# A change to a kernel

A Trainium2 kernel in raw Bass for eight cores. Each change is traced through the code before it is run; then its result is given, and at the end why.

## The inputs

From the reference program:

~~~python
D_MODEL = 2048
BATCH = 1
SEQ = 512
DEPTH = 1
D_RNN = 2048
RNN_BLOCKS = 16
RNN_BLOCK = D_RNN // RNN_BLOCKS
RNN_CONV = 4
LRU_C = 8.0
D_CONV = 2048
CONF_WIDTH = 31
MEM_LEN = 256
XA_HEADS = 4
XA_HEAD_DIM = D_MODEL // XA_HEADS
N_KEYS = 128
N_EXPERTS = N_KEYS * N_KEYS
PEER_HEADS = 8
PEER_KEY_DIM = 128
PEER_HALF = PEER_KEY_DIM // 2
PEER_TOPK = 16
PEER_HK = PEER_HEADS * PEER_TOPK
PEER_TOKEN_BLOCK = 128
DN_ALPHA = (2 * DEPTH) ** 0.25
DN_BETA = (8 * DEPTH) ** -0.25
LN_EPS = 1e-5
IN_WIDTH = 2 * D_RNN + 2 * D_CONV + 2 * D_MODEL
IN_SPLITS = (D_RNN, 2 * D_RNN, 2 * D_RNN + D_CONV, 2 * D_RNN + 2 * D_CONV, 2 * D_RNN + 2 * D_CONV + D_MODEL)
kernel_name = 'hybrid_rglru_conformer_peer_deepnorm'
~~~

The reference program's inputs, by name, type and shape, before any split over the cores:

~~~text
x: float32 [1, 512, 2048]
mem: float32 [1, 256, 2048]
w_in: float32 [1, 2048, 12288]
b_in: float32 [1, 12288]
rnn_conv_w: float32 [1, 4, 2048]
rnn_conv_b: float32 [1, 2048]
rnn_w_a: float32 [1, 16, 128, 128]
rnn_b_a: float32 [1, 2048]
rnn_w_x: float32 [1, 16, 128, 128]
rnn_b_x: float32 [1, 2048]
rnn_lambda: float32 [1, 2048]
w_rnn_out: float32 [1, 2048, 2048]
conf_dw_w: float32 [1, 31, 2048]
conf_dw_b: float32 [1, 2048]
conf_ln_g: float32 [1, 2048]
conf_ln_b: float32 [1, 2048]
w_conf_out: float32 [1, 2048, 2048]
b_conf_out: float32 [1, 2048]
w_mix_out: float32 [1, 2048, 2048]
ln1_g: float32 [1, 2048]
ln1_b: float32 [1, 2048]
xa_w_q: float32 [1, 2048, 2048]
xa_w_k: float32 [1, 2048, 2048]
xa_w_v: float32 [1, 2048, 2048]
xa_w_o: float32 [1, 2048, 2048]
ln2_g: float32 [1, 2048]
ln2_b: float32 [1, 2048]
peer_w_q: float32 [1, 2048, 1024]
peer_sub_keys: float32 [1, 2, 128, 64]
peer_u: float32 [1, 16384, 2048]
peer_v: float32 [1, 16384, 2048]
ln3_g: float32 [1, 2048]
ln3_b: float32 [1, 2048]
~~~

## The kernel

This version passes the check below. Parts that the changes do not touch are left out, as marked.

~~~python
from contextlib import ExitStack
import concourse.bass as bass
from concourse import mybir
F32 = mybir.dt.float32
F32R = mybir.dt.float32r
U32 = mybir.dt.uint32
ACT = mybir.ActivationFunctionType
ALU = mybir.AluOpType
AX_X = mybir.AxisListType.X
CORES = 8
P = 128
D = 2048
HALF = D // 2
SEQ = 512
OWN = SEQ // CORES
KC = D // P
HK = KC // 2
BANK = 512
M = 256
RNN_K, CONF_K = 4, 31
WIN = 96
HALO = WIN - OWN
HEADS, HD = 4, 512
HC = HD // P
PH, NK, TOPK, PKH = 8, 128, 16, 64
# ... lines 26 to 28 left out
GELU_C = 0.7978845608028654
GELU_A = 0.044715
COLS = {}
# ... lines 32 to 34 left out
    COLS[_name] = _n
    _n += _w
NCOLS = _n
IDENT, PAIRS, ONES, DIAG, STACK = range(5)
ROWS = ("b_cg", "b_ca", "b_grnn", "b_gconf", "b_out")
LN_ROWS = ("g1", "be1", "g2", "be2", "g3", "be3")
NLN = len(LN_ROWS)
SLOTS_ALL = 13
PARTS = PHH
QUADS = OWN // PARTS
QUAD = P // PARTS
# ... lines 46 to 53 stand in the diff
class Count:
    def __init__(self, sem, known):
        self.sem, self.known, self.values = sem, known, {}
    def mark(self, name):
        assert name not in self.values, name
        self.values[name] = len(self.values) + 1
        return 1
# ... lines 61 to 77 stand in the diff
LATER = [(n, k) for n in ("mix", "q") for k in range(KC)] + [("k", c) for c in HEAD_CHUNKS]
LATER += [(n, k) for n in ("v", "xo", "pq") for k in range(HK if n == "pq" else KC)]
def load_order():
    order = []
    for q, t in enumerate(FIRST):
        order += [("xw", q), t]
    order += [("xr", 0)]
    for c, tiles in enumerate(SLOTS):
        for i, t in enumerate(tiles):
            order.append(t)
# ... lines 88 to 90 left out
def program(nc, dram, known):
    top = ExitStack()
    counts = {}
    with top:
        def sb(name, shape, dt=F32, ctx=top):
            return ctx.enter_context(nc.sbuf_tensor(name, shape, dt))
        def sem(name):
            return top.enter_context(nc.semaphore(name))
        def count(name):
            counts[name] = Count(sem(name), known.get(name) if known else None)
            return counts[name]
        psum = top.enter_context(nc.psum_tensor("psum", [P, 8, BANK], F32))
        def pair(p):
            return psum[:, 2 * p:2 * p + 2, :].rearrange("p b n -> p (b n)")
        consts = sb("consts", [P, 5 * P])
        square = [consts[:, k * P:(k + 1) * P] for k in range(5)]
        vec = sb("vec", [P, NCOLS])
# ... lines 108 to 114 left out
        xres = sb("residual", [P, HALF])
        cwin = sb("conf_window", [P, KC * WIN])
        hown = sb("h_own", [P, HALF])
        actx = ExitStack()
        xc = sb("lru_conv", [P, SEQ], ctx=actx)
        r1 = {i: sb(f"conv{i}", [P, HALF], ctx=actx) for i in range(4)}
        xp = sb("lru_padded", [P, RNN_K - 1 + SEQ], ctx=actx)
        la, ix, av, tv, sq = (sb(f"lru_{n}", [P, SEQ], ctx=actx) for n in ("la", "ix", "a", "tanh", "root"))
        gw = sb("lru_gates", [P, 2 * GATES], ctx=actx)
        mask = sb("mask", [P, SEQ], ctx=actx)
# ... lines 125 to 160 left out
        t1, t2, gfm = tm
        sp = [cst[:, k * KC:(k + 1) * KC] for k in range(8)]
        *cst_sum, conf_mean, conf_sd = (cstat[:, k * OWN:(k + 1) * OWN] for k in range(4))
        cwq, keys = cwin[:, 0:HALF], cwin[:, HALF:HALF + 2 * NK]
        qk_tm = [t1, hown]
        cand, eq, junk = cwq, hown, [t1, t2]
# ... lines 167 to 175 stand in the diff
        def slots_of(name, k=0):
            v = vec[:, COLS[name] + k * KC:COLS[name] + (k + 1) * KC]
            return v.unsqueeze(2).to_broadcast([P, KC, OWN])
        def by_slot(v):
            return v.rearrange("p (s t) -> p s t", t=OWN)
        V, A, E, G = count("vector_done"), count("scalar_done"), count("tensor_done"), count("pool_done")
        tile_used = count("tile_used")
# ... lines 183 to 187 left out
        row_in = {n: sem(f"in_{n}") for n in ("b_cg0", "b_cg1", "b_ca0", "b_ca1") + ROWS[2:]}
# ... lines 189 to 192 left out
        before = {}
# ... lines 194 to 200 left out
        def tile(t):
            return ring[place[t]]
# ... lines 203 to 207 left out
        def load_row(eng, name, dst):
            if name[:-1] in row_names:
                src = dram["rows"][ROWS.index(name[:-1])]
                k = int(name[-1])
                for n, start, w in ((OWN, 0, BANK), (HALO, BANK, M)):
                    for b in range(P // n):
                        part = src[k * HALF + b * w:k * HALF + (b + 1) * w]
                        eng.dma_start(dst[b * n:(b + 1) * n, start:start + w], part.unsqueeze(0).to_broadcast([n, w]))\
                           .then_inc(row_in[name], 16)
                return
            src = dram["rows"][ROWS.index(name)]
            for k in range(2):
                eng.dma_start(dst[k * OWN:(k + 1) * OWN, :],
                              src[k * HALF:(k + 1) * HALF].unsqueeze(0).to_broadcast([OWN, HALF]))\
                   .then_inc(row_in[name], 16)
        with nc.Block() as block:
            @block.sync
            def _(sp):
                def load(t):
                    if t[0] == "xw":
                        sp.dma_start(x[:, t[1] * D:(t[1] + 1) * D], dram["xw"][t[1]]).then_inc(x_in[t[1]], 16)
                        return
                    if before[t] is not None:
                        sp.wait_ge(tile_used.sem, tile_used.at(before[t]))
                    n = dram[t[0]].shape[-1]
                    sp.dma_start(tile(t)[:, 0:n], dram[t[0]][t[1]]).then_inc(loaded[place[t]], 16)
                def load_gates(c):
                    i = c // GATE_PAIR
                    if i > 1:
# ... lines 237 to 243 stand in the diff
                        sp.dma_start(vec[:, :], dram["vecs"]).then_inc(vec_in, 16)
                        sp.dma_start(mask[:, :], dram["mask"].to_broadcast([P, SEQ])).then_inc(mask_in, 16)
                        sp.dma_start(consts[:, :], dram["consts"]).then_inc(const_in, 16)
                        load_gates(0)
                        load_gates(GATE_PAIR)
                    if t == ("rnn", KC - 1):
                        sp.wait_ge(tile_used.sem, tile_used.at(("xr", KC - 1)))
                        sp.dma_start(mem[:, :].rearrange("p (m n) -> p m n", m=2),
                                     dram["mem"].rearrange("(m p) n -> p m n", p=P)).then_inc(mem_in, 16)
# ... lines 253 to 260 stand in the diff
                        sp.dma_start(keys, dram["keys"]).then_inc(keys_in, 16)
                sp.wait_ge(A.sem, A.at("x2_hi"))
                sp.wait_ge(V.sem, V.at("x2_lo"))
                for part, src in enumerate((x2_hi, x2_lo)):
                    for k in range(2):
                        sp.dma_start(x_rows[part * OWN:(part + 1) * OWN, k * HALF:(k + 1) * HALF].bitcast(F32),
                                     src[k * OWN:(k + 1) * OWN, :].bitcast(F32)).then_inc(rows_moved, 16)
                for b in range(2):
                    sp.wait_ge(V.sem, V.at(f"ln3_x{b}"))
                    sp.dma_start(dram["out"][:, b * BANK:(b + 1) * BANK], xres[:, b * BANK:(b + 1) * BANK])\
                      .then_inc(out_sent, 16)
                sp.wait_ge(out_sent, 32)
            @block.gpsimd
# ... lines 274 to 293 stand in the diff
                for g in range(PARTS):
                    pool.memset(wide_e[g][:, :], 0.0).then_inc(G.sem, G.mark(f"wide_e{g}"))
                    pool.memset(wide_g[g][:, :], 0.0).then_inc(G.sem, G.mark(f"wide_g{g}"))
                pool.iota(iota_u[:, :], [[1, TOPK]], base=0, channel_multiplier=0).then_inc(G.sem, G.mark("iota"))
                for g in range(2 * OWN):
                    if g < OWN and g % QUADS == 0:
                        pool.wait_ge(V.sem, V.at(f"rows{g // QUADS}"))
                    if g < SLOTS_ALL:
                        pool.wait_ge(tile_used.sem, tile_used.at(last[g]))
                    else:
                        old = g - SLOTS_ALL
                        if old < OWN:
                            pool.wait_ge(V.sem, V.at(f"dot{old}_1"))
# ... lines 307 to 313 left out
            def _(pe):
                def square_tile(p, lhs, t, first, last, w=HALF):
# ... lines 316 to 321 left out
                    ins.then_inc(tile_used.sem, tile_used.mark(t))
                def window_tile(t):
# ... lines 324 to 335 left out
                    ins.then_inc(tile_used.sem, tile_used.mark(t))
                def transposes(name, src, p, halves_of=None):
                    for j in range(HK):
                        if halves_of and j % 4 == 0:
                            pe.wait_ge(V.sem, V.at(f"{halves_of}{j // 4}"))
                        ins = pe.transpose(psum[:, 2 * p + j // 4, (j % 4) * P:(j % 4 + 1) * P],
                                           src[:, j * P:(j + 1) * P], square[IDENT])
# ... lines 343 to 354 stand in the diff
                    pe.wait_ge(gw_in[c // GATE_PAIR % 2], 16 * (c // GATE_PAIR // 2 + 1))
                    pe.wait_ge(V.sem, V.at(f"conv{c}_{RNN_K - 1}"))
                    if c:
                        pe.wait_ge(A.sem, A.at(f"thi{c - 1}"))
                    for j in range(2):
                        start = (c % (2 * GATE_PAIR)) * 2 * P + j * P
                        ins = pe.matmul(psum[:, 2 + j, :], gw[:, start:start + P], xc[:, :], start=True, stop=True)
                    ins.then_inc(E.sem, E.mark(f"gates{c}"))
                def window_transposes(k):
                    pe.wait_ge(V.sem, V.at(f"c{k}"))
                    for to, start, matrix in ((win_own["cg"], 0, IDENT), (win_halo["cg"], BANK, DIAG)):
                        for j in range(to.shape[-1] // P):
                            ins = pe.matmul(to[:, j * P:(j + 1) * P], t2[:, start + j * P:start + (j + 1) * P],
                                            square[matrix], start=True, stop=True)
                    ins.then_inc(E.sem, E.mark(f"T_c{k}"))
                def conf_stat(i):
                    pe.wait_ge(V.sem, V.at(f"conf_sum{i}"))
                    pe.matmul(psum[:, 4 + i, 0:OWN], square[ONES], cst_sum[i], start=True, stop=True)\
                      .then_inc(E.sem, E.mark(f"conf_stat{i}"))
                def lru_out(k):
                    pe.wait_ge(V.sem, V.at("gconf"))
                    pe.wait_ge(V.sem, V.at("r_first" if k < HK else f"own{k}"))
                    square_tile(3, hown[:, at(k)], ("rnn", k), k == 0, k == KC - 1)
                for q, t in enumerate(FIRST):
                    pe.wait_ge(x_in[q], 16)
# ... lines 380 to 398 stand in the diff
                        if n in ("cg0", "ca0", "ca1"):
                            window_tile(t)
                        elif n == "cg1":
                            pe.wait_ge(A.sem, A.at("cwin0_1"))
                            window_tile(t)
                        elif n == "cfo":
                            pe.wait_ge(V.sem, V.at("conf_out"))
                            square_tile(2, r1[0][:, at(k)], t, k == 0, k == KC - 1)
                        elif n == "rnn":
                            lru_out(k)
                        else:
                            if n != "gr":
# ... lines 411 to 419 stand in the diff
                transposes("merged", t1, 2)
                pe.wait_ge(A.sem, A.at("merged_fm"))
                pe.wait_ge(V.sem, V.at("merged_fm"))
                def norm_row(n, i, p):
                    pe.wait_ge(ln_in, 32)
                    row = 2 * (n - 1) + i
                    for b in range(2):
                        ins = pe.matmul(psum[:, 2 * (p + i) + b, :], row_pick[:, row * P:(row + 1) * P],
# ... lines 428 to 436 left out
                for k in range(KC):
                    square_tile(3, t2[:, at(k)], ("mix", k), k == 0, k == KC - 1)
                    if k in (5, 7, 9, 11):
                        i = (k - 5) // 2
                        if i >= 2:
                            done = V if i % 2 else A
                            pe.wait_ge(done.sem, done.at(f"mem_t{i - 2}"))
# ... lines 444 to 588 left out
                for n in range(OWN):
# ... lines 590 to 597 left out
                    for k in range(2):
                        i = 2 * n + k
                        if i >= 3:
                            pe.wait_ge(V.sem, V.at(f"dot{(i - 3) // 2}_{(i - 3) % 2}"))
# ... lines 602 to 606 left out
                        ins.then_inc(E.sem, E.mark(f"row{n}_{k}"))
                pe.wait_ge(V.sem, V.at(f"dot{OWN - 1}_1"))
# ... lines 609 to 624 left out
            def _(act):
                def window_tanh(k):
                    act.wait_ge(V.sem, V.at(f"cg{k}"))
                    act.activation(t1[:, 0:BANK + M], t1[:, 0:BANK + M], ACT.Tanh, scale=0.5)\
                       .then_inc(A.sem, A.mark(f"th_c{k}"))
                def window_in(k):
                    act.wait_ge(E.sem, E.at(f"T_c{k}"))
                    for i, (n, src, w) in enumerate(((OWN, win_own["cg"], BANK), (HALO, win_halo["cg"], M))):
                        to = HALO if n == OWN else 0
                        win = cwin[:, :].rearrange("p (b j h t) -> p b j h t", b=P // n, h=2, t=WIN)
                        act.activation(win[:, :, :, k, to:to + n],
                                       src.rearrange("p (j b t) -> p b j t", b=P // n, t=n),
                                       ACT.Copy, scale=0.5).then_inc(A.sem, A.mark(f"cwin{k}_{i}"))
                def lru_first(c):
                    act.wait_ge(V.sem, V.at(f"xp{c}"))
                    if c:
                        act.wait_ge(V.sem, V.at(f"ix{c - 1}"))
                    act.activation(xc[:, :], xp[:, 0:SEQ], ACT.Identity, scale=col("rnn_w", c),
                                   bias=col("rnn_b", c)).then_inc(A.sem, A.mark(f"conv{c}_0"))
                def lru_second(c):
                    act.wait_ge(E.sem, E.at(f"gates{c}"))
                    if c:
                        act.wait_ge(V.sem, V.at(f"own{c - 1}"))
                    act.activation(la[:, :], psum[:, 2, :], ACT.Tanh, bias=half_b[:, c:c + 1], scale=0.5)\
                       .then_inc(A.sem, A.mark(f"thr{c}"))
                    act.activation(ix[:, :], psum[:, 3, :], ACT.Tanh, bias=half_b[:, KC + c:KC + c + 1], scale=0.5)\
                       .then_inc(A.sem, A.mark(f"thi{c}"))
                    act.wait_ge(V.sem, V.at(f"la{c}"))
                    act.activation(tv[:, :], la[:, :], ACT.Tanh, scale=decay[:, c:c + 1])\
                       .then_inc(A.sem, A.mark(f"tanh{c}"))
                    act.activation(sq[:, :], la[:, :], ACT.Exp, scale=decay[:, KC + c:KC + c + 1])\
                       .then_inc(A.sem, A.mark(f"a2{c}"))
                    act.activation(av[:, :], la[:, :], ACT.Exp, scale=decay[:, c:c + 1])\
                       .then_inc(A.sem, A.mark(f"a{c}"))
                    act.wait_ge(V.sem, V.at(f"m2{c}"))
                    act.activation(sq[:, :], sq[:, :], ACT.Sqrt, scale=-1.0).then_inc(A.sem, A.mark(f"root{c}"))
                def first_bank(name, dst, p, scale=1.0):
                    act.activation(dst[:, 0:BANK], psum[:, 2 * p, :], ACT.Copy, scale=scale)\
                       .then_inc(A.sem, A.mark(name))
                act.wait_ge(V.sem, V.at("sp_abs"))
                act.activation(sp[0], sp[1], ACT.Exp, scale=-1.0).then_inc(A.sem, A.mark("sp_exp"))
                act.wait_ge(V.sem, V.at("sp_w"))
# ... lines 667 to 708 stand in the diff
                           .then_inc(A.sem, A.mark("conf_sd"))
# ... lines 710 to 716 stand in the diff
                    act.wait_ge(V.sem, V.at(f"{name}_mean"))
                    act.activation(scratch, z, ACT.Square, bias=stat[:, 2:3], accum_out=stat[:, 1:2])\
                       .then_inc(A.sem, A.mark(f"{name}_sum1"))
# ... lines 720 to 722 left out
                for i in (0, 2):
                    act.wait_ge(E.sem, E.at(f"T_mem{i}"))
                    act.activation(mem_t[:, i * 4 * M:(i + 1) * 4 * M], pair(0), ACT.Copy)\
# ... lines 726 to 728 left out
                act.wait_ge(tile_used.sem, tile_used.at(("mix", KC - 1)))
                first_bank("x1_fm", t2, 0)
                act.wait_ge(tile_used.sem, tile_used.at(("q", KC - 1)))
# ... lines 732 to 734 left out
                def keys_out(j):
                    act.wait_ge(tile_used.sem, tile_used.at(("k", HEAD_CHUNKS[j * HC + HC - 1])))
# ... lines 737 to 752 left out
                def p_mem_in(g):
                    act.wait_ge(E.sem, E.at(f"pm{g}_0"))
                    act.activation(pm_t[:, g * D:g * D + HALF], pair(1), ACT.Copy).then_inc(A.sem, A.mark(f"pm{g}_0"))
# ... lines 756 to 768 left out
                act.wait_ge(tile_used.sem, tile_used.at(("v", HK - 1)))
# ... lines 770 to 774 left out
                act.wait_ge(tile_used.sem, tile_used.at(("xo", KC - 1)))
                first_bank("x2_fm", t2, 0)
                act.activation(x2_hi[:, :], xres[:, :], ACT.Copy).then_inc(A.sem, A.mark("x2_hi"))
# ... lines 778 to 780 left out
                act.wait_ge(tile_used.sem, tile_used.at(("pq", HK - 1)))
                act.activation(t1[:, P:BANK], psum[:, 3, P:], ACT.Copy).then_inc(A.sem, A.mark("pq_tm_others"))
# ... lines 783 to 788 left out
                for i in range(PARTS):
                    act.wait_ge(V.sem, V.at(f"arg{i}"))
                    g = slice(i * QUADS, (i + 1) * QUADS)
                    act.activation(poly[:, g], poly[:, g], ACT.Tanh, scale=GELU_C).then_inc(A.sem, A.mark(f"gelu{i}"))
                act.wait_ge(A.sem, A.at("root_table2"))
                act.activation(stat[:, 7:8], eps[:, :], ACT.Sqrt).then_inc(A.sem, A.mark("root_table3"))
                norm("ln3", 2, xres[:, :], t1[:, :])
            @block.vector
            def _(dve):
                def own(ins, name):
                    ins.then_inc(V.sem, V.mark(name))
                    dve.wait_ge(V.sem, V.at(name))
                def window_gate(k):
                    for n in ("b_cg", "b_ca"):
                        dve.wait_ge(row_in[f"{n}{k}"], 16 * (P // OWN + P // HALO))
# ... lines 804 to 810 stand in the diff
                           .then_inc(V.sem, V.mark(f"{n}{k}"))
                    dve.wait_ge(V.sem, V.at(f"ca{k}"))
                    dve.wait_ge(A.sem, A.at(f"th_c{k}"))
                    dve.scalar_tensor_tensor(t2[:, 0:BANK + M], t1[:, 0:BANK + M], 1.0, t2[:, 0:BANK + M], ALU.add, ALU.mult)\
                       .then_inc(V.sem, V.mark(f"c{k}"))
                def lru_first(c):
                    dve.wait_ge(tile_used.sem, tile_used.at(("xr", c)))
                    if c:
# ... lines 819 to 825 stand in the diff
                        if k == 1:
                            dve.wait_ge(V.sem, V.at(f"xp{c}"))
                            dve.wait_ge(A.sem, A.at(f"conv{c}_0"))
                        else:
                            dve.wait_ge(V.sem, V.at(f"conv{c}_{k - 1}"))
# ... lines 831 to 860 stand in the diff
                    if c < HK:
                        dve.tensor_copy(hown[:, at(c)], la[:, SEQ - OWN:]).then_inc(V.sem, V.mark(f"own{c}"))
                    else:
                        dve.scalar_tensor_tensor(hown[:, at(c)], la[:, SEQ - OWN:], 0.5, gfm[:, at(c)], ALU.mult, ALU.mult)\
                           .then_inc(V.sem, V.mark(f"own{c}"))
                def spread_t(v):
                    return v.unsqueeze(1).to_broadcast([P, KC, OWN])
                def second_bank(name, dst, p, scale=None):
                    if scale is None:
# ... lines 870 to 888 left out
                own(dve.tensor_tensor(lw, lw, a4, ALU.add), "sp_9")
                dve.tensor_scalar(decay[:, 0:KC], lw, -4.0, None, ALU.mult).then_inc(V.sem, V.mark("decay0"))
                dve.tensor_scalar(decay[:, KC:], lw, -8.0, None, ALU.mult).then_inc(V.sem, V.mark("decay1"))
# ... lines 892 to 954 stand in the diff
                        b = by_slot(r1[0][:, :])
# ... lines 956 to 961 stand in the diff
                dve.wait_ge(tile_used.sem, tile_used.at(("cfo", KC - 1)))
                dve.wait_ge(row_in["b_out"], 32)
                own(dve.scalar_tensor_tensor(cwq, pair(2), 0.5, cwq, ALU.mult, ALU.add), "y_conf")
# ... lines 965 to 971 stand in the diff
                dve.wait_ge(V.sem, V.at("gated_conf"))
                dve.tensor_tensor(t1[:, :], t1[:, :], cwq, ALU.add).then_inc(V.sem, V.mark("merged"))
                dve.wait_ge(E.sem, E.at("T_merged"))
                second_bank("merged_fm", t2, 2, 0.5)
                def norm(name, bank, rows_at):
# ... lines 977 to 986 left out
                    for b in range(2):
                        part = slice(b * BANK, (b + 1) * BANK)
# ... lines 989 to 993 left out
                for i in (1, 3):
                    dve.wait_ge(E.sem, E.at(f"T_mem{i}"))
                    dve.tensor_copy(mem_t[:, i * 4 * M:(i + 1) * 4 * M], pair(1)).then_inc(V.sem, V.mark(f"mem_t{i}"))
                dve.wait_ge(tile_used.sem, tile_used.at(("mix", KC - 1)))
# ... lines 998 to 1002 left out
                dve.wait_ge(tile_used.sem, tile_used.at(("q", KC - 1)))
# ... lines 1004 to 1006 left out
                def keys_out(j):
                    dve.wait_ge(tile_used.sem, tile_used.at(("k", HEAD_CHUNKS[j * HC + HC - 1])))
# ... lines 1009 to 1024 left out
                def p_mem_in(g):
                    dve.wait_ge(E.sem, E.at(f"pm{g}_1"))
                    dve.tensor_copy(pm_t[:, g * D + HALF:(g + 1) * D], pair(2)).then_inc(V.sem, V.mark(f"pm{g}_1"))
# ... lines 1028 to 1071 left out
                def pick_experts(g):
                    dve.wait_ge(E.sem, E.at(f"key_scores{g}"))
                    own16, place16 = s16[g], i16u[g]
                    first, second = (own16[:, k * TOPK:(k + 1) * TOPK] for k in range(2))
# ... lines 1076 to 1109 left out
                    part = slice(g * QUADS, (g + 1) * QUADS)
# ... lines 1111 to 1123 left out
                for t in range(OWN):
# ... lines 1125 to 1140 left out
                    if t % QUADS == QUADS - 1:
# ... lines 1142 to 1152 left out
                        for k in range(PARTS):
                            start, step = i * QUADS * OWN + k, OWN + PARTS
                            part = slice(k * QUAD, (k + 1) * QUAD)
# ... lines 1156 to 1162 left out
def kernel(**inputs):
# ... lines 1164 to 1179 left out
    def by_slot(v):
        return v.reshape(-1, 2, HK, P).transpose(3, 0, 2, 1).reshape(P, -1)
    w_xr, w_gr, w_ca, w_cg, w_grnn, w_gconf = (a["w_in"][0][:, i * D:(i + 1) * D] for i in range(6))
    b_xr, b_gr, b_ca, b_cg, b_grnn, b_gconf = (a["b_in"][0][i * D:(i + 1) * D] for i in range(6))
# ... lines 1184 to 1212 left out
    for n in range(CORES):
        window = x[n * OWN:n * OWN + SEQ]
# ... lines 1215 to 1222 left out
        own = window[-OWN:].reshape(OWN, 2, HALF).transpose(1, 0, 2).reshape(P, HALF)
# ... lines 1224 to 1226 left out
    def build(known):
        nc = bacc.Bacc("TRN2", target_bir_lowering=False, num_devices=CORES)
        dram = {n: nc.dram_tensor(f"d_{n}", v.shape, F32, kind="ExternalInput").ap() for n, v in maps[0].items()}
        dram["out"] = nc.dram_tensor("out", (P, HALF), F32, kind="ExternalOutput").ap()
        return nc, program(nc, dram, known)
    _, known = build(None)
    nc, _ = build(known)
# ... lines 1234 to 1236 left out
~~~

## The check

Each version is built for the chip and then run in the instruction-level simulator with its race detector on. The run must end, and the outputs must be finite and agree with the reference within bounds. A version can fail by a data race, a semaphore race, a deadlock, NaN or inf, wrong values, a read of memory that it has not written, or a refusal by the build. The simulator fills memory that was never written with NaN and refuses most reads of bytes that still belong to an earlier tile.

## Change 1, to the kernel above

~~~diff
--- before.py
+++ after.py
@@ -46,8 +46,8 @@
 GATE_PAIR = 2
 GATES = GATE_PAIR * 2 * P
 EARLY_DOTS = 8
-POOL_TAPS = 18
-TAP_SLOTS = {7: range(0, 4), 8: range(4, 7), 9: range(7, 10), 10: range(10, CONF_K - POOL_TAPS)}
+TAPS = [(h, k) for h in range(2) for k in range(CONF_K)]
+TAP_SLOTS = dict(zip(range(3, 11), (8, 8, 6, 9, 6, 8, 8, 9)))
 def at(c):
     start = (c % HK) * P + (c // HK) * OWN
     return slice(start, start + OWN)
@@ -61,17 +61,13 @@
     def at(self, name):
         return self.known[name] if self.known else 1
 def mixer_order():
-    window = [(n, k) for n in ("cg0", "ca0", "cg1", "ca1") for k in range(HK)]
-    others = [(n, k) for n in ("gr", "grnn", "gconf", "cfo", "rnn") for k in range(KC)]
-    early, cfo = 10, others.index(("cfo", 0))
-    others = others[:cfo] + others[cfo + KC:cfo + KC + early] + others[cfo:cfo + KC] + others[cfo + KC + early:]
-    first, window = window[:4], window[4:]
-    slots = []
-    for n_window, n_other in zip([4, 4, 4] + [4] * 4 + [0] * 9, [2, 2, 3, 3, 3, 3, 3, 6, 7, 6, 5, 5, 7, 7, 7, 6]):
-        tiles = [others[:n_other], window[:n_window]]
-        slots.append(tiles[1] + tiles[0] if len(slots) == 6 else tiles[0] + tiles[1])
-        others, window = others[n_other:], window[n_window:]
-    return first, slots, others
+    names = ("cg0", "ca0"), ("cg1", "ca1"), ("gr", "grnn", "gconf", "rnn", "cfo")
+    window0, window1, squares = ([(n, k) for n in part for k in range(KC if part is names[2] else HK)] for part in names)
+    gr, grnn, gconf, rnn, cfo = (squares[i * KC:(i + 1) * KC] for i in range(5))
+    early, late = rnn[:KC - 4], rnn[KC - 4:]
+    slots = [window0[4:10], window0[10:], gr[:4] + window1[:3], window1[3:10], window1[10:] + gr[4:5], gr[5:12], gr[12:],
+             grnn[:7], grnn[7:], gconf[:HK], gconf[HK:], early[:6], early[6:11], early[11:] + cfo[:4], cfo[4:10], cfo[10:]]
+    return window0[:4], slots, late
 FIRST, SLOTS, REST = mixer_order()
 HEAD_ORDER = (0, 2, 1, 3)
 HEAD_CHUNKS = [hd * HC + k for hd in HEAD_ORDER for k in range(HC)]
@@ -167,9 +163,7 @@
         pq_fm = gfm
         win_own = {"cg": psum[:, 4, :], "ca": psum[:, 5, :]}
         win_halo = {"cg": psum[:, 1, 0:M], "ca": psum[:, 1, M:2 * M]}
-        SECOND_BANK = 9
-        def xr_bank(c):
-            return psum[:, c % 2 if c >= SECOND_BANK else 0, :]
+        xr_bank = psum[:, 0, :]
         KEY_BANKS = (0, 1, 6, 0)
         def col(name, k=0):
             return vec[:, COLS[name] + k:COLS[name] + k + 1]
@@ -237,7 +231,7 @@
                         sp.wait_ge(E.sem, E.at(f"gates{c - GATE_PAIR - 1}"))
                     sp.dma_start(gw[:, (i % 2) * GATES:(i % 2 + 1) * GATES], dram["gates_w"][i]).then_inc(gw_in[i % 2], 16)
                 for t in order_a:
-                    if t[0] == "xr" and t[1] % GATE_PAIR == 1 and t[1] > GATE_PAIR:
+                    if t[0] == "xr" and t[1] % GATE_PAIR == 1 and t[1] > GATE_PAIR + 1:
                         load_gates(t[1] - 1)
                     load(t)
                     if t == ("xr", 0):
@@ -253,8 +247,8 @@
                         sp.dma_start(ln_rows[:, :], dram["ln_rows"]).then_inc(ln_in, 16)
                         sp.dma_start(row_pick[:, :], dram["ln_row_pick"]).then_inc(ln_in, 16)
                     if t == ("ca0", 0):
-                        load_row(sp, "b_cg0", r1[0])
-                        load_row(sp, "b_ca0", r1[1])
+                        load_row(sp, "b_cg0", r1[2])
+                        load_row(sp, "b_ca0", r1[3])
                 for t in order_b:
                     load(t)
                     if t == ("pq", 0):
@@ -274,20 +268,6 @@
             def _(pool):
                 pool.memset(eps[:, :], EPS).then_inc(G.sem, G.mark("eps"))
                 pool.memset(xp[:, 0:RNN_K - 1], 0.0).then_inc(G.sem, G.mark("pad"))
-                pool.wait_ge(A.sem, A.at("cwin1_1"))
-                pool.wait_ge(V.sem, V.at("c1"))
-                win = cwin[:, :].rearrange("p (s t) -> p s t", t=WIN)
-                for k in range(CONF_K - POOL_TAPS, CONF_K):
-                    first = k == CONF_K - POOL_TAPS
-                    dst = r1[2] if first else r1[3]
-                    if not first:
-                        pool.wait_ge(G.sem, G.at(f"add{k - 1}"))
-                    pool.tensor_tensor(by_slot(dst[:, :]), win[:, :, k + 2:k + 2 + OWN], slots_of("conf_w", k), ALU.mult)\
-                        .then_inc(G.sem, G.mark(f"add{k}" if first else f"tap{k}"))
-                    if not first:
-                        pool.wait_ge(G.sem, G.at(f"tap{k}"))
-                        pool.tensor_tensor(r1[2][:, :], r1[2][:, :], r1[3][:, :], ALU.add)\
-                            .then_inc(G.sem, G.mark(f"add{k}"))
                 pool.wait_ge(V.sem, V.at("o_tm"))
                 pool.wait_ge(A.sem, A.at("o_tm"))
                 pool.memset(spread[:, :], 0.0).then_inc(G.sem, G.mark("spread"))
@@ -343,12 +323,10 @@
                     ins.then_inc(E.sem, E.mark(f"T_{name}"))
                 def xr(c):
                     in_ring(pe, ("xr", c))
-                    if c == SECOND_BANK:
-                        pe.wait_ge(A.sem, A.at("cwin1_1"))
-                    elif c:
-                        pe.wait_ge(V.sem, V.at(f"xp{c - 1 if c < SECOND_BANK else c - 2}"))
+                    if c:
+                        pe.wait_ge(V.sem, V.at(f"xp{c - 1}"))
                     for k in range(KC):
-                        ins = pe.matmul(xr_bank(c), tile(("xr", c))[:, k * P:(k + 1) * P], x[:, k * SEQ:(k + 1) * SEQ],
+                        ins = pe.matmul(xr_bank, tile(("xr", c))[:, k * P:(k + 1) * P], x[:, k * SEQ:(k + 1) * SEQ],
                                         start=k == 0, stop=k == KC - 1)
                     ins.then_inc(tile_used.sem, tile_used.mark(("xr", c)))
                 def lru_gates(c):
@@ -380,19 +358,20 @@
                     window_tile(t)
                 for c in range(KC):
                     xr(c)
-                    if c:
-                        lru_gates(c - 1)
-                    if c == 3:
+                    if c == 2:
                         pe.wait_ge(const_in, 16)
                         window_transposes(0)
-                    if c == 6:
+                    if c == 5:
+                        window_transposes(1)
+                    if c == 7:
                         pe.wait_ge(A.sem, A.at("gr_tm"))
                         pe.wait_ge(V.sem, V.at("gr_tm"))
                         transposes("gr", xres, 3)
-                    if c == 7:
-                        window_transposes(1)
+                    if c == 12:
+                        conf_stat(1)
                     for i, t in enumerate(SLOTS[c]):
-                        if i == len(SLOTS[c]) // 2:
+                        if i == (len(SLOTS[c]) + 1) // 2:
+                            lru_gates(c)
                             if c == 11:
                                 conf_stat(0)
                         n, k = t
@@ -411,9 +390,6 @@
                                 taken = "gr_bias" if n == "grnn" else "grnn"
                                 pe.wait_ge(V.sem, V.at(taken))
                             square_tile(3, xown(k), t, k == 0, k == KC - 1)
-                    if c == 12:
-                        conf_stat(1)
-                lru_gates(KC - 1)
                 for t in REST:
                     lru_out(t[1])
                 pe.wait_ge(V.sem, V.at("merged"))
@@ -667,42 +643,35 @@
                 act.activation(sp[3], sp[2], ACT.Ln).then_inc(A.sem, A.mark("sp_ln"))
                 act.wait_ge(vec_in, 16)
                 for c in range(KC):
-                    if c == 3:
-                        window_tanh(0)
+                    if c in (2, 5):
+                        window_tanh(c // 5)
                     if c == 7:
-                        window_tanh(1)
-                    if c == 6:
                         act.wait_ge(tile_used.sem, tile_used.at(("gr", KC - 1)))
                         first_bank("gr_tm", xres, 3)
+                    if c == 8:
+                        act.wait_ge(V.sem, V.at("gelu"))
+                        load_row(act, "b_grnn", xres)
+                    if c == 11:
+                        act.wait_ge(V.sem, V.at(f"conv_add1_{CONF_K - 1}"))
+                        load_row(act, "b_out", cwq)
+                    lru_first(c)
+                    if c in (2, 5):
+                        window_in(c // 5)
+                    if c == 2:
+                        act.wait_ge(V.sem, V.at("ca0"))
+                        load_row(act, "b_cg1", r1[2])
+                        load_row(act, "b_ca1", r1[3])
+                    if c == 7:
+                        act.wait_ge(V.sem, V.at("gr_arg"))
+                        act.activation(xres[:, :], xres[:, :], ACT.Tanh, scale=GELU_C).then_inc(A.sem, A.mark("gr_tanh"))
                     if c == 9:
                         act.wait_ge(V.sem, V.at("grnn"))
+                        load_row(act, "b_gconf", xres)
                         act.activation(t1[:, :], t1[:, :], ACT.Tanh, scale=0.5).then_inc(A.sem, A.mark("th_rnn"))
-                        load_row(act, "b_gconf", xres)
-                    if c == 12:
+                    if c == 11:
                         act.wait_ge(V.sem, V.at("gconf"))
                         act.dma_start(xres[:, :], dram["x_own"]).then_inc(res_in, 16)
                         act.activation(t2[:, :], t2[:, :], ACT.Tanh, scale=0.5).then_inc(A.sem, A.mark("th_conf"))
-                    if c == 12:
-                        act.wait_ge(V.sem, V.at("conf_center"))
-                        act.activation(r1[1][:, :], r1[0][:, :], ACT.Square).then_inc(A.sem, A.mark("conf_sq"))
-                    if c in (3, 7):
-                        window_in(c // 7)
-                    if c == 8:
-                        act.wait_ge(V.sem, V.at("gelu"))
-                        load_row(act, "b_grnn", xres)
-                    if c == 3:
-                        act.wait_ge(V.sem, V.at("c0"))
-                        load_row(act, "b_cg1", r1[0])
-                        load_row(act, "b_ca1", r1[1])
-                    if c:
-                        lru_second(c - 1)
-                    lru_first(c)
-                    if c == 10:
-                        act.wait_ge(V.sem, V.at("join"))
-                        load_row(act, "b_out", cwq)
-                    if c == 6:
-                        act.wait_ge(V.sem, V.at("gr_arg"))
-                        act.activation(xres[:, :], xres[:, :], ACT.Tanh, scale=GELU_C).then_inc(A.sem, A.mark("gr_tanh"))
                     if c == 12:
                         act.wait_ge(E.sem, E.at("conf_stat1"))
                         act.activation(conf_sd, psum[:, 5, 0:OWN], ACT.Sqrt, bias=eps[:, :])\
@@ -710,7 +679,10 @@
                         act.wait_ge(V.sem, V.at("conf_affine"))
                         act.activation(r1[1][:, :], r1[0][:, :], ACT.Tanh, scale=0.5)\
                            .then_inc(A.sem, A.mark("conf_tanh"))
-                lru_second(KC - 1)
+                    lru_second(c)
+                    if c == 11:
+                        act.wait_ge(V.sem, V.at("conf_center"))
+                        act.activation(r1[1][:, :], r1[0][:, :], ACT.Square).then_inc(A.sem, A.mark("conf_sq"))
                 act.wait_ge(E.sem, E.at("T_merged"))
                 first_bank("merged_fm", t2, 2, scale=0.5)
                 def norm(name, bank, z, scratch):
@@ -804,7 +776,7 @@
                     if k:
                         dve.wait_ge(E.sem, E.at("T_c0"))
                     dve.wait_ge(tile_used.sem, tile_used.at((f"ca{k}", HK - 1)))
-                    for n, to, row in (("cg", t1, r1[0]), ("ca", t2, r1[1])):
+                    for n, to, row in (("cg", t1, r1[2]), ("ca", t2, r1[3])):
                         dve.tensor_tensor(to[:, 0:BANK], win_own[n], row[:, 0:BANK], ALU.add)\
                            .then_inc(V.sem, V.mark(f"{n}{k}_own"))
                         dve.tensor_tensor(to[:, BANK:BANK + M], win_halo[n], row[:, BANK:BANK + M], ALU.add)\
@@ -819,7 +791,7 @@
                         dve.wait_ge(V.sem, V.at(f"conv{c - 1}_3"))
                     else:
                         dve.wait_ge(G.sem, G.at("pad"))
-                    dve.scalar_tensor_tensor(xp[:, RNN_K - 1:], xr_bank(c), col("b_xr", c), mask[:, :],
+                    dve.scalar_tensor_tensor(xp[:, RNN_K - 1:], xr_bank, col("b_xr", c), mask[:, :],
                                              ALU.add, ALU.mult).then_inc(V.sem, V.mark(f"xp{c}"))
                 def lru_conv(c):
                     for k in range(1, RNN_K):
@@ -831,30 +803,33 @@
                         dve.scalar_tensor_tensor(xc[:, :], xp[:, k:k + SEQ], col("rnn_w", k * KC + c), xc[:, :],
                                                  ALU.mult, ALU.add).then_inc(V.sem, V.mark(f"conv{c}_{k}"))
                 win = cwin[:, :].rearrange("p (s t) -> p s t", t=WIN)
-                def tap_product(k):
-                    dst = r1[0] if k == 0 else r1[1]
-                    own(dve.tensor_tensor(by_slot(dst[:, :]), win[:, :, k + 2:k + 2 + OWN], slots_of("conf_w", k), ALU.mult),
-                        f"tap{k}")
-                def tap_sum(k):
+                def by_half(v, h):
+                    return v.rearrange("p (j h t) -> p j h t", h=2, t=OWN)[:, :, h, :]
+                def weights_of(name, h, k=0):
+                    v = vec[:, COLS[name] + k * KC:COLS[name] + (k + 1) * KC]
+                    return v.rearrange("p (j h) -> p j h", h=2)[:, :, h].unsqueeze(2).to_broadcast([P, HK, OWN])
+                def tap(h, k):
                     if k == 0:
-                        own(dve.tensor_tensor(by_slot(r1[0][:, :]), by_slot(r1[0][:, :]), slots_of("conf_b"), ALU.add),
-                            "conv_add0")
-                    else:
-                        own(dve.tensor_tensor(r1[0][:, :], r1[0][:, :], r1[1][:, :], ALU.add), f"conv_add{k}")
-                def lru_second(c, tap=None):
+                        dve.wait_ge(A.sem, A.at(f"cwin{h}_1"))
+                    src = win[:, :, k + 2:k + 2 + OWN].rearrange("p (j h) t -> p j h t", h=2)[:, :, h, :]
+                    acc, product = by_half(r1[0][:, :], h), by_half((r1[1] if k else r1[0])[:, :], h)
+                    own(dve.tensor_tensor(product, src, weights_of("conf_w", h, k), ALU.mult), f"tap{h}_{k}")
+                    own(dve.tensor_tensor(acc, acc, product if k else weights_of("conf_b", h), ALU.add),
+                        f"conv_add{h}_{k}")
+                def lru_second(c, taps):
                     dve.wait_ge(A.sem, A.at(f"thr{c}"))
                     dve.scalar_tensor_tensor(la[:, :], la[:, :], 1.0, mask[:, :], ALU.add, ALU.mult)\
                        .then_inc(V.sem, V.mark(f"la{c}"))
                     dve.wait_ge(A.sem, A.at(f"thi{c}"))
                     dve.scalar_tensor_tensor(ix[:, :], ix[:, :], 1.0, xc[:, :], ALU.add, ALU.mult)\
                        .then_inc(V.sem, V.mark(f"ix{c}"))
-                    if tap is not None:
-                        tap_product(tap)
+                    for t in taps[:1]:
+                        tap(*t)
                     dve.wait_ge(A.sem, A.at(f"a2{c}"))
                     dve.scalar_tensor_tensor(sq[:, :], sq[:, :], 1.0, tv[:, :], ALU.add, ALU.mult)\
                        .then_inc(V.sem, V.mark(f"m2{c}"))
-                    if tap is not None:
-                        tap_sum(tap)
+                    for t in taps[1:]:
+                        tap(*t)
                     dve.wait_ge(A.sem, A.at(f"root{c}"))
                     own(dve.scalar_tensor_tensor(ix[:, :], ix[:, :], 0.5, sq[:, :], ALU.mult, ALU.mult), f"u{c}")
                     own(dve.tensor_tensor_scan(la[:, :], av[:, :], ix[:, :], 0.0, ALU.mult, ALU.add), f"h{c}")
@@ -892,63 +867,37 @@
                 dve.tensor_scalar(half_b[:, :], vec[:, COLS["b_a"]:COLS["b_a"] + 2 * KC], 0.5, None, ALU.mult)\
                    .then_inc(V.sem, V.mark("half_b"))
                 dve.wait_ge(mask_in, 16)
+                taps = list(TAPS)
                 for c in range(KC):
-                    if c == 3:
-                        window_gate(0)
+                    mine, taps = taps[:TAP_SLOTS.get(c, 0)], taps[TAP_SLOTS.get(c, 0):]
+                    if c in (2, 5):
+                        window_gate(c // 5)
                     if c == 7:
-                        window_gate(1)
-                    if c == 6:
                         dve.wait_ge(tile_used.sem, tile_used.at(("gr", KC - 1)))
                         second_bank("gr_tm", xres, 3)
-                    if c == 12:
-                        dve.wait_ge(tile_used.sem, tile_used.at(("gconf", KC - 1)))
-                        dve.wait_ge(row_in["b_gconf"], 32)
-                        dve.tensor_tensor(t2[:, :], pair(3), xres[:, :], ALU.add).then_inc(V.sem, V.mark("gconf"))
-                    if c == 6:
-                        dve.wait_ge(E.sem, E.at("T_gr"))
-                        own(dve.tensor_tensor(by_slot(gfm[:, :]), by_slot(pair(3)), slots_of("b_gr"), ALU.add), "gr_bias")
-                    if c == 12:
-                        dve.wait_ge(E.sem, E.at("conf_stat0"))
-                        own(dve.tensor_copy(conf_mean, psum[:, 4, 0:OWN]), "conf_mean")
-                        dve.tensor_tensor(by_slot(r1[0][:, :]), by_slot(r1[0][:, :]), spread_t(conf_mean), ALU.subtract)\
-                           .then_inc(V.sem, V.mark("conf_center"))
-                        dve.wait_ge(A.sem, A.at("conf_sq"))
-                        dve.tensor_reduce(cst_sum[1], r1[1][:, :].rearrange("p (s t) -> p t s", t=OWN), AX_X, ALU.add)\
-                           .then_inc(V.sem, V.mark("conf_sum1"))
-                    if c == 8:
-                        dve.wait_ge(A.sem, A.at("gr_tanh"))
-                        own(dve.scalar_tensor_tensor(gfm[:, :], xres[:, :], 1.0, gfm[:, :], ALU.add, ALU.mult), "gelu")
                     if c == 9:
-                        done, gelu = (v[:, :].rearrange("p (j h t) -> p j h t", h=2, t=OWN)[:, :, 0, :]
-                                      for v in (hown, gfm))
-                        dve.wait_ge(V.sem, V.at(f"own{HK - 1}"))
-                        dve.scalar_tensor_tensor(done, done, 0.5, gelu, ALU.mult, ALU.mult)\
-                           .then_inc(V.sem, V.mark("r_first"))
-                    if c == 7:
-                        dve.wait_ge(A.sem, A.at("cwin0_1"))
-                        dve.wait_ge(A.sem, A.at("cwin1_1"))
-                    if c:
-                        lru_second(c - 1, TAP_SLOTS[c][0] if c in TAP_SLOTS else None)
-                    lru_first(c)
-                    lru_conv(c)
-                    if c == 6:
-                        own(dve.tensor_tensor(xres[:, :], gfm[:, :], gfm[:, :], ALU.mult), "gr_sq")
-                        own(dve.tensor_scalar(xres[:, :], xres[:, :], GELU_A, 1.0, ALU.mult, ALU.add), "gr_poly")
-                        dve.tensor_tensor(xres[:, :], xres[:, :], gfm[:, :], ALU.mult).then_inc(V.sem, V.mark("gr_arg"))
-                    if c == 8:
                         dve.wait_ge(tile_used.sem, tile_used.at(("grnn", KC - 1)))
                         dve.wait_ge(row_in["b_grnn"], 32)
                         dve.wait_ge(E.sem, E.at("T_c1"))
                         dve.tensor_tensor(t1[:, :], pair(3), xres[:, :], ALU.add).then_inc(V.sem, V.mark("grnn"))
-                    if c in TAP_SLOTS:
-                        for k in TAP_SLOTS[c][1:]:
-                            tap_product(k)
-                            tap_sum(k)
-                    if c == 10:
-                        dve.wait_ge(G.sem, G.at(f"add{CONF_K - 1}"))
-                        own(dve.tensor_tensor(r1[0][:, :], r1[0][:, :], r1[2][:, :], ALU.add), "join")
+                    if c == 11:
+                        dve.wait_ge(tile_used.sem, tile_used.at(("gconf", KC - 1)))
+                        dve.wait_ge(row_in["b_gconf"], 32)
+                        dve.tensor_tensor(t2[:, :], pair(3), xres[:, :], ALU.add).then_inc(V.sem, V.mark("gconf"))
                         dve.tensor_reduce(cst_sum[0], r1[0][:, :].rearrange("p (s t) -> p t s", t=OWN), AX_X, ALU.add)\
                            .then_inc(V.sem, V.mark("conf_sum0"))
+                    if c == 12:
+                        dve.wait_ge(A.sem, A.at("conf_sq"))
+                        dve.tensor_reduce(cst_sum[1], r1[1][:, :].rearrange("p (s t) -> p t s", t=OWN), AX_X, ALU.add)\
+                           .then_inc(V.sem, V.mark("conf_sum1"))
+                    lru_first(c)
+                    lru_conv(c)
+                    if c == 7:
+                        dve.wait_ge(E.sem, E.at("T_gr"))
+                        own(dve.tensor_tensor(by_slot(gfm[:, :]), by_slot(pair(3)), slots_of("b_gr"), ALU.add), "gr_bias")
+                        own(dve.tensor_tensor(xres[:, :], gfm[:, :], gfm[:, :], ALU.mult), "gr_sq")
+                        own(dve.tensor_scalar(xres[:, :], xres[:, :], GELU_A, 1.0, ALU.mult, ALU.add), "gr_poly")
+                        dve.tensor_tensor(xres[:, :], xres[:, :], gfm[:, :], ALU.mult).then_inc(V.sem, V.mark("gr_arg"))
                     if c == 12:
                         dve.wait_ge(A.sem, A.at("conf_sd"))
                         own(dve.reciprocal(conf_sd, conf_sd), "conf_rstd")
@@ -956,6 +905,23 @@
                         own(dve.tensor_tensor(b, b, spread_t(conf_sd), ALU.mult), "conf_scaled")
                         own(dve.tensor_tensor(b, b, slots_of("conf_g"), ALU.mult), "conf_gain")
                         dve.tensor_tensor(b, b, slots_of("conf_be"), ALU.add).then_inc(V.sem, V.mark("conf_affine"))
+                    for t in mine[3:]:
+                        tap(*t)
+                    lru_second(c, mine[:3])
+                    if c == 7:
+                        dve.wait_ge(A.sem, A.at("gr_tanh"))
+                        own(dve.scalar_tensor_tensor(gfm[:, :], xres[:, :], 1.0, gfm[:, :], ALU.add, ALU.mult), "gelu")
+                        done, gelu = (v[:, :].rearrange("p (j h t) -> p j h t", h=2, t=OWN)[:, :, 0, :]
+                                      for v in (hown, gfm))
+                        dve.wait_ge(V.sem, V.at(f"own{HK - 1}"))
+                        dve.scalar_tensor_tensor(done, done, 0.5, gelu, ALU.mult, ALU.mult)\
+                           .then_inc(V.sem, V.mark("r_first"))
+                    if c == 11:
+                        dve.wait_ge(E.sem, E.at("conf_stat0"))
+                        own(dve.tensor_copy(conf_mean, psum[:, 4, 0:OWN]), "conf_mean")
+                        dve.tensor_tensor(by_slot(r1[0][:, :]), by_slot(r1[0][:, :]), spread_t(conf_mean), ALU.subtract)\
+                           .then_inc(V.sem, V.mark("conf_center"))
+                    if c == 12:
                         dve.wait_ge(A.sem, A.at("conf_tanh"))
                         dve.scalar_tensor_tensor(r1[0][:, :], r1[1][:, :], 1.0, r1[0][:, :], ALU.add, ALU.mult)\
                            .then_inc(V.sem, V.mark("conf_out"))
@@ -965,7 +931,6 @@
                 dve.wait_ge(A.sem, A.at("th_conf"))
                 dve.scalar_tensor_tensor(cwq, t2[:, :], 1.0, cwq, ALU.add, ALU.mult)\
                    .then_inc(V.sem, V.mark("gated_conf"))
-                lru_second(KC - 1)
                 dve.wait_ge(tile_used.sem, tile_used.at(("rnn", KC - 1)))
                 dve.wait_ge(A.sem, A.at("th_rnn"))
                 own(dve.scalar_tensor_tensor(t1[:, :], t1[:, :], 1.0, pair(3), ALU.add, ALU.mult), "gated_rnn")
~~~

### Trace

1. Diff inventory, in order.
 - Constants: `POOL_TAPS` is gone. `TAPS` lists (half, tap) pairs, and `TAP_SLOTS` gives counts for c = 3..10.
 - `mixer_order`: new distribution of window, gr, grnn, gconf, rnn and cfo tiles. `REST` is rnn 12..15.
 - `xr_bank` is always PSUM bank 0.
 - Sync: `load_gates` now triggers from `xr` 5 onward. The first bias rows go to `r1[2]` and `r1[3]`.
 - Pool: the tap loop is removed, with its waits on `cwin1_1` and `c1`.
 - PE: `lru_gates(c)` moves inside slot c; transposes and statistics move.
 - ACT: the loop is reordered, `lru_second(c)` now falls in the same trip, and the `b_out` load waits on `conv_add1_30`.
 - DVE: window rows come from `r1[2]` and `r1[3]`. There are new `by_half`, `weights_of` and `tap`; `lru_second` takes a list; the loop is reordered.

2. Counts. 8+8+6+9+6+8+8+9 = 62 = 2*31, so every tap is issued once. The slot lengths are 6, 6, 7, 7, 7, 7, 4, 7, 9, 8, 8, 6, 5, 5, 6, 6. Window 0 has 16 tiles: 4 in `FIRST`, then 6 and 6. Window 1 is 3+7+6 = 16, gr is 4+1+7+4 = 16, rnn is 6+5+1+4 and cfo is 4+6+6. No tile is lost or repeated.

3. Are the gate weights in time? `load_gates(4)` waits for `gates1`, the last reader of that half of `gw`, and is issued at `xr` 5. PE needs it in slot 4 at i = 4. `gates1` is issued in slot 1, so Sync can advance. For c = 14 the wait is on `gates11`, again far behind. The placement of `xr` in `load_order` is left out. On the printed lines there is no cycle through `gw`.

4. Is bank 0 safe with one buffer? `xr(c)` waits on `xp{c - 1}`, DVE's read of the bank. DVE reads after `tile_used.at(("xr", c))`. Both directions are covered. The halo banks are a separate bank 1, and the gates use 2 and 3.

5. LRU trip, c = 2. DVE waits for `ca0` tile 7, used in slot 1, and writes t1 and t2. ACT's `window_tanh(0)` waits on `cg0`, and DVE then makes `c0`. PE, after `xr(2)`, transposes on `c0` into banks 4 and 1. ACT does `lru_first(2)`, then `window_in(0)` on `T_c0`. PE's `cg1` tiles wait for `cwin0_1`. The rows `b_cg1` and `b_ca1` overwrite `r1[2]` and `r1[3]` only after `ca0`, the last read of the first rows. `lru_gates(2)` waits for `conv2_3` and `thi1`. These waits make no cycle.

6. xc reuse: ACT's `conv{c}_0` overwrites xc. PE's read for `gates{c-1}` is behind ACT's own wait on it in `lru_second(c - 1)`, and DVE's read is behind `ix{c - 1}`. Closed.

7. Late trips. At c = 11 DVE makes `gconf` and `conf_sum0` before `lru_first(11)`. PE issues rnn 0..2, then gates 11 and `conf_stat(0)`. DVE makes `conf_center` at the end, and ACT makes `conf_sq` after it. At c = 12 DVE waits on `conf_sq`; PE, past `xr(12)`, issues `conf_stat(1)` on `conf_sum1`. ACT makes `conf_sd`, DVE makes `conf_affine`, ACT makes `conf_tanh`, and both do `lru_second(12)`. Gates 12 stand at i = 3 of slot 12, behind rnn 6..8, which need only `r_first` and `own8`. cfo starts in slot 13 and waits for `conf_out`, made at the end of DVE's trip 12. No cycle appears here.

8. Geometry of a tap. `window_in(k)` writes the parity-k slots of cwin. `tap(h, k)` reads parity h, columns k+2 to k+66, with a maximum of 96 = WIN. Weights and accumulator take the same parity, each [128, 8, 64]. The access is in bounds and both inputs are SBUF starting at partition 0, so they are legal for VectorE.

9. Does every tap see its window? Only k == 0 waits for `cwin{h}_1`. At c = 3 other taps could come first. DVE's `lru_conv(3)` waits for `conv3_0`, which ACT issues after `cwin0_1` in trip 2, and the count on the same ACT semaphore has passed it. So the window read is ordered, even for a tap other than 0.

10. In what order do the taps run? DVE at c = 3 has mine = (0,0)..(0,7). The code runs

 `for t in mine[3:]:` / `tap(*t)`

 and only afterwards `lru_second(c, mine[:3])`. The first tap executed is therefore (0,3), then 4, 5, 6, 7. Next comes (0,0) inside `lru_second`, followed by (0,1) and (0,2).

11. What does (0,3) read? With k = 3 the product goes to `r1[1]`, since `(r1[1] if k else r1[0])`. Then comes `own(dve.tensor_tensor(acc, acc, product if k else ..., ALU.add)`, where acc is the parity-0 half of `r1[0]`. Who wrote `r1[0]` before this? The bias rows, its former early contents, now go to `r1[2]` and `r1[3]`, both at the Sync load and at ACT's c = 2 load. No other printed line writes `r1[0]` before the taps. Its first writer is `tap(0, 0)`, which runs five taps later. The add reads SBUF that was never written; the simulator holds NaN there.

12. Aftermath. `tap(0, 0)` writes its product over `r1[0]`, so the NaN is erased, and taps 3..7 of half 0 are lost. At c = 7 mine is (1,0)..(1,5). Taps 3, 4 and 5 of half 1 run first on the unwritten parity-1 half, and (1,0) then overwrites them. Eight taps in all would be missing from the convolution, so even a run that survived the read would give finite wrong values.

13. Remaining places. `load_row(act, "b_out", cwq)` at c = 11 waits for `conv_add1_30`. c = 10 has nine taps, (1,22)..(1,30); (1,25)..(1,30) run first and then (1,22)..(1,24). The name `conv_add1_30` is therefore marked before the reads of cwin by (1,22)..(1,24). Is the DMA into cwq, part of cwin, then unordered? ACT reaches c = 11 only after `lru_second(10)`, which waits for `m2` at V after (1,22) alone. (1,23) and (1,24) come between `m2` and the wait for `root10`. ACT may issue `load_row` after `root10` with those taps still reading cwin columns 0..1023. That is a possible data race, but at c = 10, long after c = 3.

14. Weighing. The read of unwritten `r1[0]` at c = 3 is certain on every schedule and comes first. The race on cwq at the start of c = 11 and the lost taps come later. The forecast is a failure at the first executed tap, as a read of never-written memory. It may be reported as NaN on the way, with wrong values next if neither is trapped.

Verdict before the run: it reads memory that it has not written, or goes out of bounds (chance of passing: 3 in 100).

### Result

The version read memory that it had not written, or went out of bounds.

~~~text
RuntimeError: Attempt to read data for sbuf tensor conv0 (id: 33) accessed memory that's uninitialized
~~~

## Trying a fix

Steps 10 and 11 found this: `conv0` (id: 33) is `r1[0]`, read uninitialized by tap (0,3). A repair must keep `TAPS` order across both consumers. Splitting before the last three also closes step 13's early `conv_add1_30`, which moving only tap 0 would not.

~~~diff
--- before.py
+++ after.py
@@ -906,7 +906,7 @@
                         own(dve.tensor_tensor(b, b, slots_of("conf_g"), ALU.mult), "conf_gain")
                         dve.tensor_tensor(b, b, slots_of("conf_be"), ALU.add).then_inc(V.sem, V.mark("conf_affine"))
-                    for t in mine[3:]:
+                    for t in mine[:-3]:
                         tap(*t)
-                    lru_second(c, mine[:3])
+                    lru_second(c, mine[-3:])
                     if c == 7:
                         dve.wait_ge(A.sem, A.at("gr_tanh"))
~~~

Each half now starts with tap 0, which writes its part of `r1[0]`, and all 62 taps run once. `conv_add1_30` becomes the last tap mark, so the `b_out` load follows every window read. No wait or buffer is added. The remaining risk is a fault hidden by the early stop, such as a wait cycle in a late trip or parity-1 window writes beside parity-0 reads; the printed waits show neither as a conflict. Chance of passing: 85 in 100.

The patched version passed the check.

The run confirms that the uninitialized read is gone and that no hidden fault stops the check; the patched version was not run on a chip. The patch cures the fault. It adds no wait and gives up no part of the change, since the last three taps still run inside `lru_second`. The run does not prove that the `b_out` race existed; the code shows it, and the same two lines mend it. No other printed place needs mending. The order before the patch is stricter than the fault needs: tap 0 must come first in its half, and the tap whose mark the `b_out` load awaits must come last, but the taps between only add to the sum.

## Why change 1 failed

The deciding rule comes from the code: tap 0 starts the sum of its half, so it must run before the other taps of that half.

Before the change, `lru_second` got `TAP_SLOTS[c][0]` and ran first, and `TAP_SLOTS[c][1:]` followed, so tap order held.

A chip would be harmed (not run): by the code, eight taps are lost, and the values are wrong.

The trace in hindsight. Steps 10 and 11 decided it, and the passing run bears them out.

One detail of step 7 is too narrow: rnn 6 to 8 need more than `r_first` and `own8`, since `lru_out` also waits for `gconf`. VectorE makes that mark early in trip 11, so the finding of no cycle stands.

The result settles the doubt in step 14 between a refused read and NaN. It does not test the race of step 13, since the run stopped earlier. By the code that race is real: (1,23) and (1,24) follow `conv_add1_30`, which the `b_out` load into `cwq` waits for. In the patched version `conv_add1_30` is the last tap's mark, so the race is absent.

Step 3 left the placement of `xr` in `load_order` open, and the fault found in steps 10 and 11 did not rest on it.

To carry over. When a list of accumulation steps is split between two call sites and the first element initialises the sum, write out the order in which the slices execute and check that this element comes first. Check too that any mark used as "all taps done" belongs to the tap that runs last.
